# A change to a kernel

A Trainium2 kernel in Tile. Each change is traced through the code before it is run; then its result is given, and at the end why.

## The inputs

From the reference program:

~~~python
D_MODEL = 1024
BATCH = 1
SEQ = 256
DEPTH = 1
HEAD_DIM = 64
SB_HEADS = 8
MB_HEADS = 8
SB_WIDTH = SB_HEADS * HEAD_DIM
MB_WIDTH = MB_HEADS * HEAD_DIM
SB_QBLOCK = 128
MB_BLOCK = 256
MB_TOPK = 3
MB_QCHUNK = 64
REL_BUCKETS = 32
REL_MAX_DIST = 128
IN_WIDTH = 3 * SB_WIDTH + 3 * MB_WIDTH + 2 * D_MODEL
N_EXPERTS = 64
N_GROUPS = 8
TOPK_GROUPS = 4
TOPK_EXPERTS = 8
EXPERT_FF = 256
SHARED_FF = 256
ROUTED_SCALE = 2.5
MOE_ROW_BLOCK = 256
N_MOD = 6
EPS = 1e-6
NEG = -1e30
D_CONV = D_MODEL
CONV_WIDTH = 3
MLA_HEADS = 8
QK_NOPE = 128
QK_ROPE = 64
V_HEAD = 128
Q_LORA = 256
KV_LORA = 128
ROPE_THETA = 10000.0
Q_BLOCK = 128
MEM_LEN = 256
MEM_HEADS = 4
MEM_HEAD_DIM = D_MODEL // MEM_HEADS
N_EXPERTS_2 = 16
EXPERT_FF_2 = 1024
CAPACITY_FACTOR = 2
IN_COLS = 3 * D_CONV + Q_LORA + KV_LORA + QK_ROPE + 2 * D_MODEL
_drawn_inputs = setup_inputs
def setup_inputs(seed=0):
    out = dict(first_inputs(seed))
    for name, value in second_inputs(seed + 1).items():
        if name != "x":
            out[name + "_2"] = value
    return out
def setup_inputs(seed=0):
    import zlib
    import numpy as np
    out = dict(_drawn_inputs(seed))
    spreads = {}
    factors = {'norm_mix_g_2': 2.917,
     'conv_b_2': 4.249,
     'q_norm_g_2': 8.0,
     'kv_norm_g_2': 8.0,
     'b_gate_2': 8.0,
     'norm_mem_g_2': 8.0,
     'norm_memkv_g_2': 8.0,
     'norm_moe_g_2': 10.209,
     'norm_final_g_2': 8.031}
    for name, (base, spread) in spreads.items():
        noise = np.random.default_rng([zlib.crc32(name.encode()), seed]).standard_normal(out[name].shape)
        drawn = base * np.exp(spread * noise) if base else spread * noise
        out[name] = __import__('jax').numpy.asarray(drawn.astype(out[name].dtype))
    for name, factor in factors.items():
        out[name] = (out[name] * factor).astype(out[name].dtype)
    return out
~~~

## The kernel

This version passes the check below. Parts that the changes do not touch are left out, as marked.

~~~python
import math
from collections import deque
from contextlib import ExitStack, nullcontext
import numpy as np
import concourse.bass as bass
import concourse.tile as tile
from concourse import mybir
from concourse.masks import make_identity
F32 = mybir.dt.float32
F32R = mybir.dt.float32r
BF16 = mybir.dt.bfloat16
I32 = mybir.dt.int32
AF = mybir.ActivationFunctionType
ALU = mybir.AluOpType
AX = mybir.AxisListType.X
PSUM = bass.MemoryType.PSUM
DRAM = bass.MemoryType.DRAM
P = 128
T = 256
D = 1024
KD = D // P
EPS = 1e-6
NEG = -1e30
FB = 9
N_EXP = 64
N1, N2 = 4, 36
CAP1, CAP2, CAP4 = 128, 64, 32
def _group_pairs():
# ... lines 29 to 42 stand in the diff
def tap(nc, name, ap):
    if TAP is not None and name in TAP:
        nc.sync.dma_start(TAP[name], ap)
def body(tc, I, out):
    nc = tc.nc
    ctx = ExitStack()
    const = ctx.enter_context(tc.tile_pool(name="const", bufs=1))
    dram = ctx.enter_context(tc.tile_pool(name="dram", bufs=1, space=DRAM))
    banks = {}
    def open_banks(stack, phase, **bufs):
        banks["pool"] = stack.enter_context(tc.tile_pool(name="psum_" + phase, bufs=1, space=PSUM))
        banks["bufs"] = bufs
    def bank(tag="d"):
        return banks["pool"].tile([P, 512], F32, name="ps_" + tag, tag=tag, bufs=banks["bufs"][tag])
    def big(slot, shape, dt, name):
        return const.tile(shape, dt, name=name, tag=f"m{slot}")
    def quarters(slot, name):
        t = big(slot, [P, 4, 512], F32, name)
        n = [0]
        def take():
            n[0] += 1
            return t[:, (n[0] - 1) % 4]
        return take
    lanes = deque()
    def ring_tile():
        w = big(lanes[0], [P, 2048], F32, "w")
        lanes.rotate(-1)
        return w
    def add_lanes(*ids):
        lanes.extend(ids)
    def drop_lanes(*ids):
        for i in ids:
            lanes.remove(i)
    def load(src):
        w = ring_tile()
        w = w[:, :src.shape[-1]]
        nc.sync.dma_start(w, src)
        return w
    def cload(name, shape, dt=F32, eng=None):
        t = const.tile(shape, dt, name="c_" + name)
        (eng or nc.scalar).dma_start(t, I[name])
        return t
    vec = cload("vec", list(I["vec"].shape), eng=nc.sync)
    xT = big(0, [P, KD, T], F32, "xT")
    def col(name, n):
        o = VEC[name]
        return vec[:, o:o + n]
    ident = const.tile([P, P], F32, name="ident")
    make_identity(nc, ident)
# ... lines 92 to 96 left out
    nc.vector.tensor_add(ident2, ident[:, :64], ident[:, 64:])
# ... lines 98 to 103 left out
    before = const.tile([P, T], BF16, name="before")
# ... lines 105 to 110 left out
    def squares(pool, acc, src, ks, scale=None, eng=None):
        for k in ks:
            sq = acc if k == 0 else pool.tile([P, T], F32, name="sq", tag="t1", bufs=5)
            last = nc.scalar.activation(sq, src[:, k], AF.Square, scale=1.0 if scale is None else scale[:, k:k + 1])
# ... lines 115 to 118 left out
        ps = bank("t")
# ... lines 120 to 122 left out
    def rsqrt_of(pool, ms, width, after=None):
# ... lines 124 to 126 left out
        nc.vector.tensor_scalar(m, ms, 1.0 / width, EPS, op0=ALU.mult, op1=ALU.add)
# ... lines 128 to 134 left out
        nc.scalar.activation(y, y, AF.Exp, scale=-0.5)
        t = new("rs1")
        nc.vector.tensor_mul(t, y, y)
        nc.vector.scalar_tensor_tensor(t, t, -0.5, m, op0=ALU.mult, op1=ALU.mult)
        r = pool.tile([P, n], F32, name="rstd", tag="rrow" if n == T else "rs", bufs=2 if n == T else 8)
        nc.vector.scalar_tensor_tensor(r, t, 1.5, y, op0=ALU.add, op1=ALU.mult)
        return r
    def rows(dst, r, tag="t"):
        ps = bank(tag)
        for b in range(2):
            nc.tensor.matmul(ps[:, b * P:(b + 1) * P], r[:, b:b + 1].to_broadcast([P, P]), ident, start=True, stop=True)
        nc.vector.tensor_copy(dst, ps[:, :T])
        return dst
    def order(late, early):
        tc.add_manual_dep(late.ins, early.ins.name,
# ... lines 150 to 163 left out
    def split(src, hi, lo, eng=nc.vector):
        nc.scalar.copy(hi, src)
        eng.tensor_sub(lo, src, hi.bitcast(F32))
# ... lines 167 to 188 left out
    class Split:
        def __init__(self, *slots):
            self.slots = deque(slots)
        def chunk(self, w, nk, ncols, eng=nc.vector):
            hs, ls = [], []
            n2 = max(nk // 2, 1)
            for u in range(nk // n2):
                hl = big(self.slots[0], [P, 2, 1024], F32R, "whl")
                self.slots.rotate(-1)
                hi, lo = hl[:, 0, :n2 * ncols], hl[:, 1, :n2 * ncols]
                split(w[:, u * n2 * ncols:(u + 1) * n2 * ncols], hi, lo, eng)
                hs.append(hi.rearrange("p (k n) -> p k n", k=n2))
                ls.append(lo.rearrange("p (k n) -> p k n", k=n2))
# ... lines 202 to 212 left out
        def tok(self, src, ah, al, ncols, nk, evac, loaded=None, eng=nc.vector):
            hv, lv = self.chunk(load(src) if loaded is None else loaded, nk, ncols, eng)
            for j in range(ncols // 256):
                ps = bank("d").rearrange("p (b n) -> p b n", b=2)
                for k in range(nk):
                    for b in range(2):
                        o = slice(b * P, (b + 1) * P)
# ... lines 220 to 227 left out
    add_lanes(17, 18, 19, 20, 5, 6, 10, 12, 13)
# ... lines 229 to 233 left out
    def ada(ps, u, first, last, pair):
        for half in range(2):
            w = load(I["w_ada"][2 * pair + half]).rearrange("p (k n) -> p k n", k=4)
            for j in range(4):
                mm = nc.tensor.matmul(ps[32 * j:32 * j + 32], scz[:, 4 * half + j, 31 - u:63 - u], w[:, j],
                                 start=(first and half == 0), stop=(last and half == 1),
# ... lines 240 to 260 left out
    for k in range(KD):
        nc.scalar.activation(hm_hi[:, k], hm[:, k], AF.Copy, scale=gm[:, k:k + 1])
        nc.vector.scalar_tensor_tensor(hm_lo[:, k], hm[:, k], gm[:, k:k + 1], hm_hi.bitcast(F32)[:, k],
                                       op0=ALU.mult, op1=ALU.subtract)
# ... lines 265 to 267 left out
    nc.vector.tensor_copy(rmc, rsqrt_of(pa, token_sums(acc), D, last))
    rm = rows(pa.tile([P, T], F32, name="rm"), rmc)
    for k in range(KD):
        nc.gpsimd.tensor_scalar(hm[:, k], hm[:, k], gm[:, k:k + 1], 0.0, op0=ALU.mult, op1=ALU.add)
# ... lines 272 to 287 left out
    r1 = rstd_of(pa, xT, KD, D)
# ... lines 289 to 292 left out
    for i in range(4):
        mm = ada(ps_a, i, i == 0, i == 3, i)
        if i < 3:
            wk.append(load(I["w_mem_kv"][i + 1]))
# ... lines 297 to 301 left out
    bias = big(11, [P, 8, 256], F32, "bias")
    for i in range(4):
        ps = bank("t")
        f = nc.tensor.matmul(ps, flip, relU[:, 2 * i:2 * i + 2].rearrange("p a n -> p (a n)"), start=True, stop=True)
        order(f, mm)
        nc.vector.tensor_copy(bias[:, 2 * i:2 * i + 2].rearrange("p a n -> p (a n)"), ps)
    A1 = pa.tile([P, KD], F32, name="A1")
    nc.vector.scalar_tensor_tensor(A1, mod[:, 1], 1.0, col("norm1_g", KD), op0=ALU.add, op1=ALU.mult)
    h_hi = big(8, [P, KD, T], F32R, "h_hi")
    h_lo = big(9, [P, KD, T], F32R, "h_lo")
    for k in range(KD):
        nc.scalar.activation(xr[:, k], xr[:, k], AF.Identity, scale=A1[:, k:k + 1], bias=mod[:, 0, k:k + 1])
        split(xr[:, k], h_hi[:, k], h_lo[:, k])
    drop_lanes(5, 6, 10, 12, 13)
# ... lines 316 to 327 left out
    def qk_chunk(nm, c, base):
        def evac(j, ps):
            nc.scalar.activation(qk[nm][:, 2 * c:2 * c + 2], ps, AF.Copy, scale=0.125 if nm[0] == "q" else 1.0)
# ... lines 331 to 371 left out
    def scores(lhs, rhs, n, i0, l0, nl, r0, nr, stop=True):
        pss = [bank("s").rearrange("p (h q) -> p h q", q=nr) for _ in range(2)]
        for i in range(n):
            for r in range(2):
                q = slice(64 * r, 64 * r + 64)
# ... lines 377 to 379 left out
    def softplus(ps, nq, name):
# ... lines 381 to 383 left out
        nc.scalar.activation(t, t, AF.Exp, scale=-1.0)
        nc.scalar.activation(t, t, AF.Ln, bias=1.0)
        sp = (keep() if nq == P else spl()).rearrange("p (h q) -> p h q", q=nq)
        nc.vector.scalar_tensor_tensor(sp.rearrange("p h q -> p (h q)"), f, 0.0, t, op0=ALU.max, op1=ALU.add)
# ... lines 388 to 396 left out
    def av(nm, v, j, a0, a1):
        ps = bank("t").rearrange("p (a t) -> p a t", a=2)
# ... lines 399 to 407 left out
        split(ps, oc[nm][0][:, 2 * j:2 * j + 2], oc[nm][1][:, 2 * j:2 * j + 2])
# ... lines 409 to 425 left out
    def mb_p(n, i0, qb):
# ... lines 427 to 429 left out
        for r in range(2):
            s = pa.tile([P, n, nk], F32, name="mb_s", tag="t512", bufs=3)
            nc.vector.tensor_add(s, pss[r], bias[:, 2 * i0 + r:2 * (i0 + n - 1) + r + 1:2, T - nk:])
            m = pa.tile([P, n], F32, name="mb_m", tag="mbm", bufs=4)
            nc.vector.reduce_max(m, s, axis=AX)
            nc.vector.tensor_scalar(m, m, -1.0, 0.0, op0=ALU.mult, op1=ALU.add)
            l = pa.tile([P, n], F32, name="mb_l", tag="mbl", bufs=4)
            for i in range(n):
                nc.scalar.activation(s[:, i], s[:, i], AF.Exp, bias=m[:, i:i + 1], accum_out=l[:, i:i + 1])
            nc.vector.reciprocal(l, l)
            p = (keep() if nk == P else spl()).rearrange("p (h q) -> p h q", h=n)
            for i in range(n):
                nc.gpsimd.tensor_scalar(p[:, i], s[:, i], l[:, i:i + 1], 0.0, op0=ALU.mult, op1=ALU.add)
            ps_.append(p)
# ... lines 444 to 446 left out
    for j in range(2):
        p1 = mb_p(2, 2 * j, 1)
        a0 = []
        for r in range(2):
            ps = bank("t").rearrange("p (h q) -> p h q", h=2)
            for i in range(2):
                nc.tensor.transpose(ps[:, i, :P], p0[r][:, 2 * j + i], ident)
                nc.tensor.transpose(ps[:, i, P:], p1[r][:, i, :P], ident)
            a = aTs().rearrange("p (h q) -> p h q", h=2)
            nc.vector.tensor_copy(a, ps)
            a0.append(a)
        ps = bank("t").rearrange("p (h q) -> p h q", h=4)
        for r in range(2):
            for i in range(2):
                nc.tensor.transpose(ps[:, 2 * r + i], p1[r][:, i, P:], ident)
# ... lines 462 to 464 left out
    add_lanes(10, 12, 13)
# ... lines 466 to 473 left out
    nc.vector.scalar_tensor_tensor(A2, mod[:, 4], 1.0, col("norm2_g", KD), op0=ALU.add, op1=ALU.mult)
    B2 = mod[:, 3]
    ps = bank("t")
    for k in range(KD):
        nc.tensor.matmul(ps[:, :64], B2[:, k:k + 1].to_broadcast([P, P]), wr[:, k], start=(k == 0),
# ... lines 479 to 490 left out
    for c in range(2):
        gts = []
        for u in range(2):
            gts.append(gmb().rearrange("p (a t) -> p a t", a=2))
            g_chunk(gts[u], 4 + 2 * c + u)
        def ev_mb(j, ps):
            k = 4 * c + 2 * j
            nc.vector.tensor_mul(gts[j], ps, gts[j])
            nc.gpsimd.tensor_add(gts[j], gts[j], sg_sb[:, k:k + 2])
            split(gts[j], m_hi[:, k:k + 2], m_lo[:, k:k + 2])
        SP.feat(I["w_branch_mb"][c], oc["mb"][0], oc["mb"][1], 512, 4, ev_mb)
    b2row = big(6, [P, D], F32, "b2row")
    for q in range(2):
        ps = bank("t")
        for k in range(4):
            nc.tensor.matmul(ps[:, k * P:(k + 1) * P], B2[:, 4 * q + k:4 * q + k + 1].to_broadcast([P, P]), ident,
                             start=True, stop=True)
        nc.vector.tensor_copy(b2row[:, q * 512:(q + 1) * 512], ps)
    hx = big(7, [P, KD, T + 1], F32, "hx")
    nc.vector.tensor_copy(hx[:, :, T], B2)
    h2 = hx[:, :, :T]
    acc = pa.tile([P, T], F32, name="acc", tag="acc", bufs=2)
    ps_lg = bank("s")
    for c in range(4):
        def ev_x(j, ps):
            for a in range(2):
                k = 2 * c + a
                nc.vector.scalar_tensor_tensor(xT[:, k], ps[:, a], mod[:, 2, k:k + 1], xT[:, k],
                                               op0=ALU.mult, op1=ALU.add)
        SP.feat(I["w_out"][c], m_hi, m_lo, 256, KD, ev_x)
        squares(pa, acc, xT, (2 * c, 2 * c + 1), eng=nc.vector if c == 3 else nc.gpsimd)
        for k in (2 * c, 2 * c + 1):
            r = 64 * (k % 2)
            nc.tensor.matmul(ps_lg[r:r + 64, :T], wra[:, k], xT[:, k], start=(k < 2), stop=(k >= KD - 2),
                             tile_position=(0, r))
            nc.scalar.activation(h2[:, k], xT[:, k], AF.Copy, scale=A2[:, k:k + 1])
    tap(nc, "x1", xT)
    drop_lanes(10, 12, 13)
    wv = [big(10 + c, [P, 2048], F32, "wv") for c in range(4)]
    for c in range(4):
        nc.sync.dma_start(wv[c], I["w_mem_kv"][4 + c])
    r2 = rsqrt_of(pa, token_sums(acc), D, sig_last[0])
    r2c = const.tile([P, 2], F32, name="r2c")
    nc.gpsimd.tensor_copy(r2c, r2)
    lgT = pa.tile([P, T], F32, name="lgT")
    nc.vector.tensor_copy(lgT, ps_lg[:, :T])
    ps = bank("t").rearrange("p (b e) -> p b e", b=2)
    score = const.tile([P, 2, 64], F32, name="score")
    for b in range(2):
        nc.tensor.matmul(ps[:, b, :64], lgT[:, b * P:(b + 1) * P], ident2, start=True, stop=True)
        nc.vector.scalar_tensor_tensor(score[:, b], ps[:, b, :64], r2[:, b:b + 1], b0, op0=ALU.mult, op1=ALU.add)
    r2row = rows(const.tile([P, T], F32, name="r2row"), r2)
    b1.close()
    b2 = ExitStack()
    open_banks(b2, "b2", d=1, t=2, g=1, u=1, y=2, c=1)
# ... lines 546 to 552 stand in the diff
    for b in range(2):
        for g in range(8):
            nc.vector.max(g8[:, 8 * b + g], choice[:, b, 8 * g:8 * g + 8])
    gs = pm.tile([P, 2, 16], F32, name="gs")
    nc.vector.memset(gs, 4.0 * NEG)
    nc.vector.tensor_add(gs[:, :, :8], g8[:, :, 0].rearrange("p (b g) -> p b g", b=2),
                         g8[:, :, 1].rearrange("p (b g) -> p b g", b=2))
    gt = pm.tile([P, 2, 8], F32, name="gt")
    gr = pm.tile([P, 2, 16], F32, name="gr")
    for b in range(2):
        nc.vector.max(gt[:, b], gs[:, b])
    nc.vector.memset(gt[:, :, 4:], 4.0 * NEG)
    for b in range(2):
        nc.vector.match_replace(gr[:, b], gt[:, b], gs[:, b], 8.0 * NEG)
    gm = pm.tile([P, 2, 8], F32, name="gm")
    nc.vector.tensor_tensor(gm, gr[:, :, :8], gs[:, :, :8], op=ALU.not_equal)
    gn = pm.tile([P, 2, 8], F32, name="gn")
    nc.vector.tensor_scalar(gn, gm, 1.0, -NEG, op0=ALU.subtract, op1=ALU.mult)
    v8 = lambda t: t.rearrange("p b (g e) -> p b g e", g=8)
    bg = lambda t: t[:, :, :, None].to_broadcast([P, 2, 8, 8])
    mc = pm.tile([P, 2, 64], F32, name="mc")
    nc.vector.tensor_mul(v8(mc), v8(choice), bg(gm))
    nc.vector.tensor_add(v8(mc), v8(mc), bg(gn))
    t8 = pm.tile([P, 2, 8], F32, name="t8")
    mr = pm.tile([P, 2, 64], F32, name="mr")
    for b in range(2):
        nc.vector.max(t8[:, b], mc[:, b])
        nc.vector.match_replace(mr[:, b], t8[:, b], mc[:, b], 8.0 * NEG)
    sel = pm.tile([P, 2, 64], F32, name="sel")
    nc.vector.tensor_tensor(sel, mr, mc, op=ALU.not_equal)
    selb = pm.tile([P, 2, 64], BF16, name="selb")
    nc.vector.tensor_copy(selb, sel)
    cc = pm.tile([64, 1], F32, name="cc")
    ps = bank("t").rearrange("p (u e) -> p u e", u=2)
    for b in range(2):
        nc.tensor.matmul(ps[:64, 0, :64], onesb[:, :64], selb[:, b], start=(b == 0), stop=(b == 1))
    for b in range(2):
        count_pe = nc.tensor.matmul(ps[:64, 1, :1], selb[:, b], onesb[:, :1], start=(b == 0), stop=(b == 1))
    nc.vector.tensor_copy(cc, ps[:64, 1, :1])
    crow = pm.tile([64, 64], F32, name="crow")
    nc.vector.tensor_copy(crow, ps[:64, 0, :64])
    gtr = pm.tile([64, 64], F32, name="gtr")
    nc.vector.tensor_scalar(gtr, crow, cc, 0.0, op0=ALU.is_gt, op1=ALU.add)
    same = pm.tile([64, 64], F32, name="same")
    nc.vector.tensor_scalar(same, crow, cc, 0.0, op0=ALU.is_equal, op1=ALU.add)
    nc.gpsimd.affine_select(out=same, in_=same, pattern=[[-1, 64]], base=0, channel_multiplier=1,
                            compare_op=ALU.is_gt, fill=0.0)
# ... lines 600 to 603 left out
    nc.vector.tensor_scalar(perm, iota[:64, :64], pos, 0.0, op0=ALU.is_equal, op1=ALU.add)
# ... lines 605 to 609 left out
    ps = bank("t").rearrange("p (u n) -> p u n", u=2)
    for u in range(2):
        idx_pe = nc.tensor.matmul(ps[:32, u, :64], ec[:, u], perm, start=True, stop=True)
    idx = pm.tile([1, 64], I32, name="idx")
    idx_dve = nc.vector.tensor_copy(idx, ps[:1, 0, :64])
    cso = pm.tile([1, 64], F32, name="cso")
    nc.vector.tensor_copy(cso, ps[:1, 1, :64])
    wt = pm.tile([P, 2, 64], F32, name="wt")
    nc.vector.tensor_mul(wt, score, sel)
    ws = pm.tile([P, 2], F32, name="ws")
    nc.vector.reduce_sum(ws, wt, axis=AX)
    nc.vector.reciprocal(ws, ws)
    for b in range(2):
        nc.vector.tensor_scalar(wt[:, b], wt[:, b], ws[:, b:b + 1], 2.5, op0=ALU.mult, op1=ALU.mult)
    ps = bank("t")
    nc.tensor.matmul(ps[:64, :T], selb[:, 0], before, start=True, stop=False)
    nc.tensor.matmul(ps[:64, P:T], selb[:, 1], before[:, :P], start=False, stop=True)
    ps2 = bank("t").rearrange("p (u t) -> p u t", u=2)
    for b in range(2):
        nc.tensor.transpose(ps2[:64, 0, b * P:(b + 1) * P], sel[:, b], ident)
        nc.tensor.transpose(ps2[:64, 1, b * P:(b + 1) * P], wt[:, b], ident)
    sw = pm.tile([64, 2, T], F32, name="sw")
    nc.vector.tensor_copy(sw, ps2[:64])
    selT, wT = sw[:, 0], sw[:, 1]
    rkT = pm.tile([64, T], F32, name="rkT")
    nc.vector.scalar_tensor_tensor(rkT, ps[:64, :T], 1.0, selT, op0=ALU.add, op1=ALU.mult)
    nc.vector.tensor_scalar(rkT, rkT, 1.0, 0.0, op0=ALU.subtract, op1=ALU.add)
    rkTb = pm.tile([64, T], BF16, name="rkTb")
    nc.vector.tensor_copy(rkTb, rkT)
    over = pm.tile([1, 64], F32, name="over")
    nc.vector.tensor_tensor(over, cso, caprow, op=ALU.is_gt)
    flag = pm.tile([1, 1], F32, name="flag")
    nc.vector.reduce_max(flag, over, axis=AX)
    flagi = pm.tile([1, 1], I32, name="flagi")
    nc.vector.tensor_copy(flagi, flag)
    ps = bank("t").rearrange("p (u b n) -> p u b n", u=2, b=2)
    for b in range(2):
        nc.tensor.matmul(ps[:, 0, b, :64], rkT[:, b * P:(b + 1) * P], perm, start=True, stop=True)
        nc.tensor.matmul(ps[:, 1, b, :64], wT[:, b * P:(b + 1) * P], perm, start=True, stop=True)
    rkS = pm.tile([P, 2, 64], F32, name="rkS")
    nc.vector.tensor_copy(rkS, ps[:, 0, :, :64])
    wS = pm.tile([P, 2, 64, 2], F32R, name="wS")
    nc.scalar.copy(wS[:, :, :, 0], ps[:, 1, :, :64])
    nc.vector.tensor_sub(wS[:, :, :, 1], ps[:, 1, :, :64], wS.bitcast(F32)[:, :, :, 0])
    capc = pm.tile([64, 1], F32, name="capc")
    lt = pm.tile([64, 2], F32, name="lt")
    nc.vector.tensor_scalar(lt[:, 0:1], pos, float(N1), float(CAP1 - CAP2), op0=ALU.is_lt, op1=ALU.mult)
    nc.vector.tensor_scalar(lt[:, 1:2], pos, float(N1 + N2), float(CAP2 - CAP4), op0=ALU.is_lt, op1=ALU.mult)
    nc.vector.tensor_add(capc, lt[:, 0:1], lt[:, 1:2])
    nc.vector.tensor_scalar(capc, capc, float(CAP4), 0.0, op0=ALU.add, op1=ALU.add)
    wov = pm.tile([64, T], F32, name="wov")
# ... lines 661 to 679 stand in the diff
                if u == 0:
# ... lines 681 to 705 stand in the diff
                ps = bank("d")
                for k in range(KD):
                    nc.tensor.matmul(ps[:, :256], hm[:, k, b * P:(b + 1) * P], w[:, k], start=(k == 0),
                                     stop=(k == KD - 1))
# ... lines 710 to 716 stand in the diff
            for a in range(2):
                o = (2 * j + a) * P
                for f in range(2):
                    nc.tensor.matmul(ps[:, a], w[:, f, o:o + P], sgl[:, f], start=(f == 0), stop=(f == 1))
            nc.vector.tensor_add(y1[:, 2 * j:2 * j + 2], ps, y1[:, 2 * j:2 * j + 2])
    add_lanes(16)
    xgs, yys = deque((3, 4)), deque((14, 15))
    def eload(tensor, reg, half):
        w = ring_tile()
        src = tensor[bass.ds(reg, 1)] if half is None else tensor[bass.ds(reg, 1), half]
# ... lines 727 to 733 stand in the diff
            for b in range(2):
                nc.vector.tensor_tensor(
# ... lines 736 to 741 stand in the diff
            ps = bank("g").rearrange("p (a s) -> p a s", a=2)
            for a in range(2):
                k = 2 * q + a
                for b in range(2):
                    m = G[:, b].rearrange("p g s -> p (g s)")
                    nc.tensor.matmul(ps[:, a], ht_hi[:, b, k * P:(k + 1) * P], m, start=(b == 0), stop=False)
                    nc.tensor.matmul(ps[:, a], ht_lo[:, b, k * P:(k + 1) * P], m, start=False, stop=(b == 1))
            nc.scalar.copy(xg[:, 2 * q:2 * q + 2], ps)
        for g, (i0, n) in enumerate(groups):
            expert_group(i0, n, G[:, :, g], xg[:, :, g * P:(g + 1) * P])
    def expert_group(i0, n, G, xg):
        cap = P // n
        tp = lambda j: dict(tile_position=(0, cap * j)) if n > 1 else {}
        regs, first = [], []
        for j in range(n):
            with tc.issue_after(issued[-8]) if len(issued) >= 8 else nullcontext():
                regs.append(nc.sync.value_load(idx[0:1, i0 + j:i0 + j + 1], min_val=0, max_val=63))
            first.append(eload(I["w_gu"], regs[j], 0))
        ps = bank("t")
        for j in range(n):
            c = permb[:, i0 + j:i0 + j + 1]
            nc.tensor.matmul(ps[cap * j:cap * (j + 1), :T],
                             bass.AP(tensor=c.tensor, offset=c.offset, ap=[c.ap[0], [0, cap]]), rkTb,
                             start=True, stop=True, **tp(j))
        S = pe.tile([P, T], F32R, name="S", tag="S")
        nc.vector.tensor_scalar(S, ps[:, :T], slotc(n), 0.0, op0=ALU.is_equal, op1=ALU.add)
        ps = bank("t")
        for b in range(2):
            nc.tensor.matmul(ps[:, :2 * n], G[:, b], wS[:, b, i0:i0 + n].rearrange("p e u -> p (e u)"),
                             start=(b == 0), stop=(b == 1))
        wsl = pe.tile([P, 1], F32, name="wsl", tag="wsl")
        if n > 1:
            wm = pe.tile([P, 2 * n], F32, name="wm", tag="wm")
            nc.vector.tensor_mul(wm, ps[:, :2 * n], own(n))
            nc.vector.reduce_sum(wsl, wm, axis=AX)
        else:
            nc.vector.reduce_sum(wsl, ps[:, :2], axis=AX)
        pg = bank("u")
        for half in range(2):
            ws = [w.rearrange("p (k n) -> p k n", k=4)
                  for w in (first if half == 0 else [eload(I["w_gu"], r, 1) for r in regs])]
            for k in range(4):
                for j in range(n):
                    nc.tensor.matmul(pg[cap * j:cap * (j + 1)], xg[:, 4 * half + k, cap * j:cap * (j + 1)],
                                     ws[j][:, k], start=(half == 0 and k == 0), stop=(half == 1 and k == 3),
                                     **tp(j))
        sl = pe.tile([P, 256], F32, name="sl", tag="sl")
        nc.scalar.activation(sl, pg[:, :256], AF.Silu)
        act = pe.tile([P, 256], F32, name="act", tag="act")
        nc.vector.scalar_tensor_tensor(act, pg[:, 256:], wsl, sl, op0=ALU.mult, op1=ALU.mult)
        pt = bank("t")
        for f in range(2):
            nc.tensor.transpose(pt[:, f * P:(f + 1) * P], act[:, f * P:(f + 1) * P], ident)
        aT = pe.tile([P, 2, P], F32, name="aT2", tag="aT2")
        nc.scalar.copy(aT.rearrange("p f s -> p (f s)"), pt[:, :256])
        wd = [eload(I["w_down_e"], r, None).rearrange("p (f n) -> p f n", f=2) for r in regs]
        yy = big(yys[0], [P, 2, D], F32R, "yy")
        yys.rotate(1)
        yh, yl = yy[:, 0], yy[:, 1]
        for h in range(2):
            py = bank("y")
            for f in range(2):
                for j in range(n):
                    nc.tensor.matmul(py[cap * j:cap * (j + 1)], aT[:, f, cap * j:cap * (j + 1)],
                                     wd[j][:, f, h * 512:(h + 1) * 512], start=(f == 0), stop=(f == 1), **tp(j))
            split(py, yh[:, h * 512:(h + 1) * 512], yl[:, h * 512:(h + 1) * 512])
        for q in range(KD // 2):
            ps = bank("c").rearrange("p (a t) -> p a t", a=2)
            for a in range(2):
                k = 2 * q + a
                nc.tensor.matmul(ps[:, a], yh[:, k * P:(k + 1) * P], S, start=True, stop=False)
                nc.tensor.matmul(ps[:, a], yl[:, k * P:(k + 1) * P], S, start=False, stop=True)
            if i0 == GROUP_PAIRS[0][0][0]:
# ... lines 815 to 831 stand in the diff
            wc = pe.tile([P, 2], F32, name="wc", tag="wsl2")
            nc.sync.dma_start(wc, wov_d[bass.ds(e, 1)].rearrange("e (b p) -> p (e b)", p=P))
            ws = [eload(I["w_gu"], e, half).rearrange("p (k n) -> p k n", k=4) for half in range(2)]
            wd = eload(I["w_down_e"], e, None).rearrange("p (f n) -> p f n", f=2)
            aT = pe.tile([P, 2, T], F32, name="aTf", tag="yy")
            for b in range(2):
                pg = bank("u")
                for k in range(KD):
                    nc.tensor.matmul(pg, h2[:, k, b * P:(b + 1) * P], ws[k // 4][:, k % 4],
                                     start=(k == 0), stop=(k == KD - 1))
                sl = pe.tile([P, 256], F32, name="slf", tag="sl")
                nc.scalar.activation(sl, pg[:, :256], AF.Silu)
                act = pe.tile([P, 256], F32, name="actf", tag="act")
                nc.vector.scalar_tensor_tensor(act, pg[:, 256:], wc[:, b:b + 1], sl, op0=ALU.mult, op1=ALU.mult)
                pt = bank("t").rearrange("p (f s) -> p f s", f=2)
                for f in range(2):
                    nc.tensor.transpose(pt[:, f, :P], act[:, f * P:(f + 1) * P], ident)
                nc.vector.tensor_copy(aT[:, :, b * P:(b + 1) * P], pt[:, :, :P])
            for q in range(KD // 2):
                ps = bank("c").rearrange("p (a t) -> p a t", a=2)
                for a in range(2):
                    k = 2 * q + a
                    for f in range(2):
                        nc.tensor.matmul(ps[:, a], wd[:, f, k * P:(k + 1) * P], aT[:, f], start=(f == 0),
                                         stop=(f == 1))
# ... lines 857 to 863 stand in the diff
    open_banks(b3, "b3", d=2, s=3, t=3)
    drop_lanes(2, 10, 11, 12, 13, 20)
    SP = Split(3, 4, 14)
    pb = b3.enter_context(tc.tile_pool(name="pb", bufs=1))
    cos2 = pb.tile([P, T], F32, name="cos2")
    nc.gpsimd.dma_start(cos2, I["cos"])
    sin2 = pb.tile([P, T], F32, name="sin2")
    nc.gpsimd.dma_start(sin2, I["sin"])
    fg = col("final_g", KD)
    fgm = pb.tile([P, KD], F32, name="fgm")
    nc.vector.tensor_mul(fgm, fg, col("norm_mix_g", KD))
    h_hi = big(8, [P, KD, T], F32R, "h_hi")
    h_lo = big(9, [P, KD, T], F32R, "h_lo")
    def scaled_split(k, g):
        nc.scalar.activation(h_hi[:, k], xT[:, k], AF.Copy, scale=g[:, k:k + 1])
        nc.vector.scalar_tensor_tensor(h_lo[:, k], xT[:, k], g[:, k:k + 1], h_hi.bitcast(F32)[:, k],
                                       op0=ALU.mult, op1=ALU.subtract)
    for k in range(KD):
        nc.vector.scalar_tensor_tensor(xT[:, k], y1[:, k], mod[:, 5, k:k + 1], xT[:, k], op0=ALU.mult, op1=ALU.add)
        scaled_split(k, fgm)
    acc, acc2 = [pb.tile([P, T], F32, name="acc", tag="acc", bufs=2) for _ in range(2)]
    squares(pb, acc, xT, range(KD))
    last = squares(pb, acc2, xT, range(KD), scale=fg, eng=nc.vector)
    r1 = rsqrt_of(pb, token_sums(acc), D, last)
    m2 = pb.tile([P, 2], F32, name="m2")
    nc.vector.tensor_mul(m2, r1, r1)
    nc.vector.tensor_mul(m2, m2, token_sums(acc2))
    r12 = rsqrt_of(pb, m2, D)
    nc.vector.tensor_mul(r12, r12, r1)
    r12r = rows(pb.tile([P, T], F32, name="r12r"), r12)
    rb = r12r[:, None, :].to_broadcast([P, 2, T])
    def rope(dst, ps, n, cs, sn):
        sw = t512().rearrange("p (a t) -> p a t", a=2)[:, :n]
        for q in range(4):
            o = 32 * (q ^ 1)
            (nc.scalar.copy if q % 2 else nc.vector.tensor_copy)(sw[32 * q:32 * q + 32], ps[o:o + 32])
        nc.vector.tensor_mul(dst, ps, cs[:, None, :].to_broadcast([P, n, T]))
        nc.gpsimd.tensor_mul(sw, sw, sn[:, None, :].to_broadcast([P, n, T]))
        nc.gpsimd.tensor_add(dst, dst, sw)
    t512 = quarters(7, "t512")
    tsm = quarters(2, "tsm")
    cq = tsm().rearrange("p (a t) -> p a t", a=2)
    SP.feat(I["w_in2"][12], h_hi, h_lo, 256, KD, lambda j, ps: nc.vector.tensor_mul(cq, ps, rb))
    ckv = pb.tile([P, 1, T], F32, name="ckv")
    krT = pb.tile([P, 1, T], F32, name="krT")
    cosr = pb.tile([P, T], F32, name="cosr")
    nc.gpsimd.tensor_mul(cosr, cos2, r12r)
# ... lines 911 to 920 left out
    def conv():
        for c in range(4):
            s = slice(2 * c, 2 * c + 2)
# ... lines 924 to 926 left out
            def ev_v(j, ps):
# ... lines 928 to 930 left out
                for a in range(2):
# ... lines 932 to 934 left out
                    nc.scalar.activation(y, vp[:, a, 1:T + 1], AF.Identity, scale=cw(1),
                                         bias=col("conv_b", KD)[:, k:k + 1])
                    nc.vector.scalar_tensor_tensor(y, vp[:, a, 0:T], cw(0), y, op0=ALU.mult, op1=ALU.add)
                    nc.vector.scalar_tensor_tensor(y, vp[:, a, 2:T + 2], cw(2), y, op0=ALU.mult, op1=ALU.add)
                nc.gpsimd.tensor_mul(yc, yc, rb)
            def ev_gb(j, ps):
                nc.vector.tensor_mul(yc, ps, yc)
                split(yc, c_hi[:, s], c_lo[:, s])
# ... lines 943 to 950 left out
    for _ in range(2):
        next(cv)
    def low_norm(src, g, nk, width, into):
        r = rstd_of(pb, src, nk, width)
        for k in range(nk):
            hk = pb.tile([P, T], F32, name="hk", tag="t1", bufs=5)
            nc.vector.scalar_tensor_tensor(hk, src[:, k], g[:, k:k + 1], r, op0=ALU.mult, op1=ALU.mult)
            split(hk, into[0][:, k], into[1][:, k])
# ... lines 959 to 966 left out
    v_ml = big(13, [P, 2, D], F32, "v_ml")
# ... lines 968 to 977 left out
    def softmax(pool, ps, scale):
        m = pool.tile([P, 2], F32, name="sm_m", tag="smm", bufs=4)
        nc.vector.reduce_max(m, ps, axis=AX)
        nc.vector.tensor_scalar(m, m, -scale, 0.0, op0=ALU.mult, op1=ALU.add)
        l = pool.tile([P, 2], F32, name="sm_l", tag="sml", bufs=4)
        p = tsm().rearrange("p (b n) -> p b n", b=2)
        for b in range(2):
            nc.scalar.activation(p[:, b], ps[:, b], AF.Exp, bias=m[:, b:b + 1], scale=scale,
                                 accum_out=l[:, b:b + 1])
        nc.vector.reciprocal(l, l)
        for b in range(2):
            nc.gpsimd.tensor_scalar(p[:, b], p[:, b], l[:, b:b + 1], 0.0, op0=ALU.mult, op1=ALU.add)
        return p
    def flipped(p):
        pt = bank("t").rearrange("p (c q) -> p c q", c=2)
        for c in range(2):
            for b in range(2):
                nc.tensor.transpose(pt[:, c, b * P:(b + 1) * P], p[:, b, c * P:(c + 1) * P], ident)
# ... lines 996 to 998 left out
    for h in range(8):
        ps = bank("s").rearrange("p (b n) -> p b n", b=2)
        r = slice(64 * (h % 2), 64 * (h % 2) + 64)
# ... lines 1002 to 1010 left out
        split(po[:, :T], o_hi[:, h], o_lo[:, h])
    for _ in cv:
        pass
    r1r = rows(pb.tile([P, T], F32, name="r1r"), r1)
    for k in range(KD):
        nc.vector.scalar_tensor_tensor(xT[:, k], xT[:, k], fg[:, k:k + 1], r1r, op0=ALU.mult, op1=ALU.mult)
    tap(nc, "xmid", xT)
    m_hi = big(11, [P, KD, T], F32R, "m_hi")
    m_lo = big(12, [P, KD, T], F32R, "m_lo")
    add_lanes(13)
    for c in range(4):
        s = slice(2 * c, 2 * c + 2)
        gc_, gm_ = [t512().rearrange("p (a t) -> p a t", a=2) for _ in range(2)]
        def ev_sg(dst, c0):
            def f(j, ps):
                nc.vector.tensor_mul(dst, ps, rb)
                for a in range(2):
                    nc.scalar.activation(dst[:, a], dst[:, a], AF.Sigmoid,
                                         bias=col("b_gate", 16)[:, c0 + a:c0 + a + 1])
# ... lines 1030 to 1032 left out
        def ev_m(j, ps):
            nc.vector.tensor_mul(gm_, ps, gm_)
            nc.gpsimd.tensor_add(gm_, gm_, gc_)
            split(gm_, m_hi[:, s], m_lo[:, s])
# ... lines 1037 to 1040 left out
    add_lanes(7, 20)
# ... lines 1042 to 1051 left out
    tap(nc, "x3", xT)
    add_lanes(11, 12)
    rm = rsqrt_of(pb, token_sums(acc), D, last)
# ... lines 1055 to 1059 left out
        ps = bank("s").rearrange("p (b n) -> p b n", b=2)
# ... lines 1061 to 1065 left out
    def mem_out(h, p):
        a = flipped(p)
        po = bank("t").rearrange("p (u q) -> p u q", u=2)
        for u in range(2):
            for c in range(2):
                nc.tensor.matmul(po[:, u], mem_v[:, c, (2 * h + u) * P:(2 * h + u + 1) * P], a[:, c],
                                 start=(c == 0), stop=(c == 1))
        split(po, om_hi[:, 2 * h:2 * h + 2], om_lo[:, 2 * h:2 * h + 2])
# ... lines 1074 to 1090 left out
    for c in range(4):
# ... lines 1092 to 1095 left out
        for k in (2 * c, 2 * c + 1):
            nc.scalar.activation(h3[:, k], xT[:, k], AF.Copy, scale=col("norm_moe_g", KD)[:, k:k + 1])
# ... lines 1098 to 1100 left out
    tap(nc, "x4", xT)
    r3 = const.tile([P, 2], F32, name="r3")
    nc.vector.tensor_copy(r3, rsqrt_of(pb, token_sums(acc), D))
# ... lines 1104 to 1107 left out
    ps = bank("t").rearrange("p (b e) -> p b e", b=2)
    lg2 = const.tile([P, 2, E2], F32, name="lg2")
    for b in range(2):
        nc.tensor.matmul(ps[:, b, :E2], lgT[:, b * P:(b + 1) * P], ident4, start=True, stop=True)
        nc.vector.tensor_scalar(lg2[:, b], ps[:, b, :E2], r3[:, b:b + 1], 0.0, op0=ALU.mult, op1=ALU.add)
# ... lines 1113 to 1115 left out
    pm = b4.enter_context(tc.tile_pool(name="pm2", bufs=1))
    pe = b4.enter_context(tc.tile_pool(name="pe2", bufs=2))
    add_lanes(3, 4, 14, 6)
    mx = pm.tile([P, 2], F32, name="mx")
    nc.vector.reduce_max(mx, lg2, axis=AX)
    nc.vector.tensor_scalar(mx, mx, -1.0, 0.0, op0=ALU.mult, op1=ALU.add)
    aff = pm.tile([P, 2, E2], F32, name="aff")
    sm = pm.tile([P, 2], F32, name="sm")
    for b in range(2):
        nc.scalar.activation(aff[:, b], lg2[:, b], AF.Exp, bias=mx[:, b:b + 1], accum_out=sm[:, b:b + 1])
    nc.vector.reciprocal(sm, sm)
    for b in range(2):
        nc.vector.tensor_scalar(aff[:, b], aff[:, b], sm[:, b:b + 1], 0.0, op0=ALU.mult, op1=ALU.add)
    ps = bank("t")
    for b in range(2):
        nc.tensor.transpose(ps[:E2, b * P:(b + 1) * P], aff[:, b], ident)
# ... lines 1132 to 1145 left out
    nc.vector.tensor_tensor_scan(rkT, selT, zero, 0.0, op0=ALU.add, op1=ALU.add)
    nc.vector.tensor_mul(rkT, rkT, selT)
    nc.vector.tensor_scalar(rkT, rkT, 1.0, 0.0, op0=ALU.subtract, op1=ALU.add)
# ... lines 1149 to 1151 left out
    nc.vector.tensor_copy(identb, ident[:E2, :E2])
    ps = bank("t").rearrange("p (b e) -> p b e", b=2)
    for b in range(2):
        nc.tensor.transpose(ps[:, b, :E2], rkT[:, b * P:(b + 1) * P], ident[:E2, :E2])
    rkS = pm.tile([P, 2, E2], F32, name="rkS2")
    nc.vector.tensor_copy(rkS, ps[:, :, :E2])
    G = big(15, [P, 2, E2, C2E], F32R, "G2")
    for b in range(2):
        nc.vector.tensor_tensor(G[:, b], iota[:, None, :C2E].to_broadcast([P, E2, C2E]),
                                rkS[:, b, :, None].to_broadcast([P, E2, C2E]), op=ALU.is_equal)
    Gf = G.rearrange("p b e s -> p b (e s)")
# ... lines 1163 to 1165 left out
    ps = bank("t").rearrange("p (q n) -> p q n", q=4)
# ... lines 1167 to 1175 left out
    ps = bank("t").rearrange("p (e q) -> p e q", e=4)
    for e in range(4):
        rep = pm.tile([P, 4, 32], F32, name=f"rep{e}")
        nc.vector.tensor_copy(rep, ident[:, None, 32 * e:32 * e + 32].to_broadcast([P, 4, 32]))
# ... lines 1180 to 1182 left out
    ht_hi = big(8, [P, 2, D], F32R, "ht2_hi")
    ht_lo = big(9, [P, 2, D], F32R, "ht2_lo")
    for b in range(2):
        for q in range(2):
            ps = bank("t")
            for k in range(4):
                nc.tensor.transpose(ps[:, k * P:(k + 1) * P], h3[:, 4 * q + k, b * P:(b + 1) * P], ident)
            o = slice(q * 512, (q + 1) * 512)
            nc.scalar.activation(ht_hi[:, b, o], ps, AF.Copy, scale=r3[:, b:b + 1])
            nc.vector.scalar_tensor_tensor(ht_lo[:, b, o], ps, r3[:, b:b + 1], ht_hi.bitcast(F32)[:, b, o],
                                           op0=ALU.mult, op1=ALU.subtract)
    xga, xgb = big(5, [P, 4, 512], F32, "xga"), big(10, [P, 4, 512], F32, "xgb")
    xg = [(xga, xgb)[k // 4][:, k % 4] for k in range(KD)]
    for k in range(KD):
        ps = bank("g")
        for b in range(2):
            nc.tensor.matmul(ps, ht_hi[:, b, k * P:(k + 1) * P], Gf[:, b], start=(b == 0), stop=False)
            nc.tensor.matmul(ps, ht_lo[:, b, k * P:(k + 1) * P], Gf[:, b], start=False, stop=(b == 1))
        (nc.scalar.copy if k % 2 else nc.vector.tensor_copy)(xg[k], ps)
    add_lanes(8, 9, 1)
    y2 = big(2, [P, KD, T], F32, "y2")
    for e in range(E2):
        ps = bank("t")
# ... lines 1206 to 1209 left out
        nc.vector.tensor_scalar(S, ps[:, :T], slotc(4), 0.0, op0=ALU.is_equal, op1=ALU.add)
# ... lines 1211 to 1219 left out
        nc.vector.scalar_tensor_tensor(act, pg[:, 256:], wsl[:, e % 4, e // 4:e // 4 + 1], sl,
                                       op0=ALU.mult, op1=ALU.mult)
        pt = bank("t").rearrange("p (f s) -> p f s", f=2)
        for f in range(2):
            nc.tensor.transpose(pt[:, f, :P], act[:, f * P:(f + 1) * P], ident)
        aT = pe.tile([P, 2, P], F32, name="aT2", tag="aT2")
        nc.scalar.copy(aT, pt[:, :, :P])
        py = bank("y")
# ... lines 1228 to 1236 left out
        split(py[:, :256], yh, yl)
        for q in range(4):
            ps = bank("c").rearrange("p (a t) -> p a t", a=2)
            r = slice(32 * q, 32 * q + 32)
# ... lines 1241 to 1251 left out
    r = rstd_of(pm, xT, KD, D, table=True, fast=True)
    of = big(10, [P, KD, T], F32, "of")
    for k in range(KD):
        nc.vector.scalar_tensor_tensor(of[:, k], xT[:, k], col("norm_final_g", KD)[:, k:k + 1], r,
                                       op0=ALU.mult, op1=ALU.mult)
# ... lines 1257 to 1284 left out
def layout(inp):
# ... lines 1286 to 1289 left out
    def addv(name, a):
        VEC[name] = sum(c.shape[1] for c in cols)
        cols.append(a)
# ... lines 1293 to 1325 left out
    o["w_down2"] = np.ascontiguousarray(
        _perm_out(g["w_exp_down_2"][0]).reshape(16, 4, 2, P, D).transpose(0, 1, 3, 2, 4)).reshape(16, 4, P, 2 * D)
# ... lines 1328 to 1341 left out
    o["w_down_e"] = np.ascontiguousarray(
        _perm_out(g["w_down_e"][0]).reshape(N_EXP, 2, P, D).transpose(0, 2, 1, 3)).reshape(N_EXP, P, 2 * D)
    o["w_gate_sh"] = _chunks(g["w_gate_sh"][0], KD, 256, True)[0]
    o["w_up_sh"] = _chunks(g["w_up_sh"][0], KD, 256, True)[0]
    o["w_down_sh"] = _chunks(_perm_out(g["w_down_sh"][0]), 2, D, False)[0]
    o["vec"] = np.ascontiguousarray(np.concatenate(cols, axis=1))
    wa = g["w_ada"][0].reshape(D, 6, P, KD).swapaxes(-1, -2).reshape(D, 6 * D)
# ... lines 1349 to 1360 left out
def kernel(**inputs):
# ... lines 1362 to 1372 left out
    return np.ascontiguousarray(y.reshape(D, T).T)[None]
~~~

## The check

Each version is built for the chip and then run in the instruction-level simulator with its race detector on. The run must end, and the outputs must be finite and agree with the reference within bounds. A version can fail by a data race, a semaphore race, a deadlock, NaN or inf, wrong values, a read of memory that it has not written, or a refusal by the build. The simulator fills memory that was never written with NaN and refuses most reads of bytes that still belong to an earlier tile. Tile gives a tile its slot at its first write; tiles of one tag take their slots in the order in which the code first writes them, while other ready work may be reordered; a deadlock over slots is found when the kernel is built. The race detector takes semaphore waits and drains, with what follows from them, as order. Queue order serves between TensorE's matmuls and transposes, except in the row-tile case below; on another engine it does not order a compute instruction's write after an earlier compute instruction's read, whatever the distance. It also counts as data races, when nothing orders them, two engines on one PSUM bank and 32-partition quadrant, reads included; two matmuls from different row tiles of one tiling mode into one bank and quadrant; and two Pool instructions in which different Q7 cores both read or both write the same 16 partitions, the cores being counted from each operand's start partition. A wait on an engine's compute instruction covers its earlier compute instructions. Most reads of SBUF or PSUM bytes last written under another tensor's name are refused, padding included.

## Change 1, to the kernel above

~~~diff
--- before.py
+++ after.py
@@ -29,14 +29,12 @@
     s = [(i, 1) for i in range(N1)]
     p = [(N1 + 2 * i, 2) for i in range(N2 // 2)]
     q = [(N1 + N2 + 4 * i, 4) for i in range((N_EXP - N1 - N2) // 4)]
-    half = len(p) // 4
-    out = [[p.pop(0), p.pop(0)] for _ in range(half)]
+    out = []
     while s or p or q:
-        g = []
-        for lst in (q, s) if q and s else (p, q) if p and q else (p, p):
-            if lst:
-                g.append(lst.pop(0))
-        out.append(g)
+        for lst in ((p, p), (q, s if s else p) if q else (p, p)):
+            g = [l.pop(0) for l in lst if l]
+            if g:
+                out.append(g)
     return out
 GROUP_PAIRS = _group_pairs()
 TAP = None
@@ -546,7 +544,23 @@
     pm = b2.enter_context(tc.tile_pool(name="pm", bufs=1))
     pe = b2.enter_context(tc.tile_pool(name="pe", bufs=2))
     y1 = big(6, [P, KD, T], F32, "y1")
+    raws = []
+    for b in range(2):
+        for q in range(2):
+            ps = bank("cdug"[2 * b + q])
+            for k in range(4):
+                nc.tensor.transpose(ps[:, k * P:(k + 1) * P], h2[:, 4 * q + k, b * P:(b + 1) * P], ident)
+            raws.append(ps)
     score_act = nc.scalar.activation(score, score, AF.Sigmoid)
+    ht_hi = big(8, [P, 2, D], F32R, "ht_hi")
+    ht_lo = big(9, [P, 2, D], F32R, "ht_lo")
+    for b in range(2):
+        for q in range(2):
+            s = slice(q * 512, (q + 1) * 512)
+            t = pe.tile([P, 512], F32, name="htt", tag="yy")
+            nc.scalar.activation(t, raws[2 * b + q], AF.Copy, scale=r2c[:, b:b + 1])
+            nc.gpsimd.tensor_add(t, t, b2row[:, s])
+            split(t, ht_hi[:, b, s], ht_lo[:, b, s], nc.gpsimd)
     choice = pm.tile([P, 2, 64], F32, name="choice")
     nc.vector.tensor_add(choice, score, rbias[:, None, :].to_broadcast([P, 2, 64]))
     g8 = pm.tile([P, 16, 8], F32, name="g8")
@@ -661,19 +675,23 @@
     nc.vector.scalar_tensor_tensor(wov, rkT, capc, wT, op0=ALU.is_ge, op1=ALU.mult)
     wov_d = dram.tile([64, T], F32, name="wov_d")
     nc.gpsimd.dma_start(wov_d, wov)
-    sgl = pe.tile([P, 2, T], F32, name="sgl", tag="yy")
-    bc = pe.tile([P, 4], F32, name="bc", tag="bc")
+    shared = []
     for u, nm in enumerate(("w_gate_sh", "w_up_sh")):
         w = load(I[nm]).rearrange("p (k n) -> p k n", k=KD)
         for a in range(2):
-            with tc.issue_after(count_pe.ins) if u else nullcontext():
-                with tc.issue_after(idx_pe.ins) if u and a else nullcontext():
+            with tc.issue_after(count_pe.ins) if u or a else nullcontext():
+                with tc.issue_after(idx_pe.ins) if u else nullcontext():
                     ps = bank(("y", "y", "c", "d")[2 * u + a])
                     for k in range(KD):
                         nc.tensor.matmul(ps[:, :T + 1], w[:, k, a * P:(a + 1) * P], hx[:, k], start=(k == 0),
                                          stop=(k == KD - 1))
-            with tc.issue_after(idx_dve.ins), tc.issue_after(score_act.ins):
-                b = bc[:, 2 * u + a:2 * u + a + 1]
+            shared.append(ps)
+    def shared_act():
+        sgl = pm.tile([P, 2, T], F32, name="sgl")
+        for u in range(2):
+            for a in range(2):
+                ps = shared[2 * u + a]
+                b = pm.tile([P, 1], F32, name=f"bc{u}{a}")
                 nc.vector.tensor_copy(b, ps[:, T:T + 1])
                 t = pe.tile([P, T], F32, name="sgt", tag="act")
                 nc.vector.tensor_mul(t, ps[:, :T], r2row)
@@ -681,25 +699,11 @@
                     nc.scalar.activation(sgl[:, a], t, AF.Silu, bias=b)
                 else:
                     nc.vector.scalar_tensor_tensor(sgl[:, a], t, b, sgl[:, a], op0=ALU.add, op1=ALU.mult)
-    ht_hi = big(8, [P, 2, D], F32R, "ht_hi")
-    ht_lo = big(9, [P, 2, D], F32R, "ht_lo")
-    for b in range(2):
-        for q in range(2):
-            ps = bank("t")
-            for k in range(4):
-                nc.tensor.transpose(ps[:, k * P:(k + 1) * P], h2[:, 4 * q + k, b * P:(b + 1) * P], ident)
-            with tc.issue_after(idx_dve.ins), tc.issue_after(score_act.ins):
-                s = slice(q * 512, (q + 1) * 512)
-                t = pe.tile([P, 512], F32, name="htt", tag="yy")
-                nc.vector.scalar_tensor_tensor(t, ps, r2c[:, b:b + 1], b2row[:, s], op0=ALU.mult, op1=ALU.add)
-                split(t, ht_hi[:, b, s], ht_lo[:, b, s])
-    for k in range(KD):
-        nc.gpsimd.tensor_mul(h2[:, k], h2[:, k], r2row)
-        with tc.issue_after(score_act.ins):
-            nc.scalar.activation(h2[:, k], h2[:, k], AF.Identity, bias=B2[:, k:k + 1])
-    tap(nc, "h2", h2)
-    mem_v = big(5, [P, 2, D], F32, "mem_v")
+        return sgl
+    mem_v = None
     def values():
+        nonlocal mem_v
+        mem_v = big(5, [P, 2, D], F32, "mem_v")
         for c in range(4):
             w = wv[c].rearrange("p (k n) -> p k n", k=KD)
             for b in range(2):
@@ -710,7 +714,7 @@
                 nc.scalar.activation(mem_v[:, b, 256 * c:256 * c + 256], ps[:, :256], AF.Copy, scale=rmc[:, b:b + 1])
                 yield
     vals = values()
-    def shared_down():
+    def shared_down(sgl):
         w = load(I["w_down_sh"]).rearrange("p (f n) -> p f n", f=2)
         for j in range(4):
             ps = bank("d").rearrange("p (a t) -> p a t", a=2)
@@ -727,7 +731,7 @@
         issued.append(nc.sync.dma_start(w, src.rearrange("e p n -> p (e n)")).ins)
         return w
     issued = []
-    def expert_pair(groups):
+    def slots(groups):
         G = pe.tile([P, 2, 2, P], F32R, name="G", tag="G")
         for g, (i0, n) in enumerate(groups):
             cap = P // n
@@ -736,6 +740,8 @@
                     G[:, b, g].rearrange("p (e s) -> p e s", e=n),
                     iota[:, None, :cap].to_broadcast([P, n, cap]),
                     rkS[:, b, i0:i0 + n, None].to_broadcast([P, n, cap]), op=ALU.is_equal)
+        return G
+    def expert_pair(groups, G):
         xg = big(xgs[0], [P, KD, 2 * P], F32, "xg")
         xgs.rotate(1)
         for q in range(KD // 2):
@@ -815,17 +821,27 @@
                 nc.vector.tensor_copy(y1[:, 2 * q:2 * q + 2], ps)
             else:
                 nc.vector.tensor_add(y1[:, 2 * q:2 * q + 2], ps, y1[:, 2 * q:2 * q + 2])
+    G = slots(GROUP_PAIRS[0])
+    sgl = shared_act()
+    add_lanes(5, 4, 15)
     for i, gp in enumerate(GROUP_PAIRS[:FB]):
-        expert_pair(gp)
+        expert_pair(gp, G)
         if i == 0:
-            shared_down()
+            drop_lanes(5, 4, 15)
+            shared_down(sgl)
         else:
             next(vals, None)
         if i in (3, 5, 7):
             add_lanes(10 + (i - 3) // 2)
+        if i + 1 < FB:
+            G = slots(GROUP_PAIRS[i + 1])
     for _ in vals:
         pass
     add_lanes(13, 2)
+    for k in range(KD):
+        nc.gpsimd.tensor_mul(h2[:, k], h2[:, k], r2row)
+        nc.scalar.activation(h2[:, k], h2[:, k], AF.Identity, bias=B2[:, k:k + 1])
+    tap(nc, "h2", h2)
     fl = nc.values_load(flagi[0:1, 0:1], min_val=0, max_val=1)
     with tc.If(fl > 0):
         with tc.For_i(0, 64, 1) as e:
@@ -857,7 +873,7 @@
                 nc.vector.tensor_add(y1[:, 2 * q:2 * q + 2], ps, y1[:, 2 * q:2 * q + 2])
     del issued[:]
     for gp in GROUP_PAIRS[FB:]:
-        expert_pair(gp)
+        expert_pair(gp, slots(gp))
     tap(nc, "y1", y1)
     b2.close()
     b3 = ExitStack()
~~~

### Trace

1. The hunks, in order.
- `_group_pairs`: a new order of expert groups.
- After `y1`: 16 transposes of `h2` into banks `"cdug"` (`raws`). `ht_hi`/`ht_lo` (slots 8, 9) move up. `htt` (tag `yy`) is built on ScalarE and GpSimd from `r2c` and `b2row`.
- Shared expert: the matmuls stay, with banks y, y, c, d kept in `shared`. Evacuation moves into `shared_act`, and `sgl` and `bc{u}{a}` move to `pm`.
- The old `ht` block and the `h2` rescale leave. `mem_v` (slot 5) is allocated inside `values`.
- `shared_down` takes `sgl`.
- `slots` splits the `G` build (tag `G`, 2 buffers) from `expert_pair`.
- Main loop: lanes 5, 4, 15 are added for pair 0, `G` is built ahead, and the `h2` rescale lands before the `If`.
- The tail calls `slots(gp)`.

2. Grouping. There are 4 s, 18 p and 6 q groups.
- The tuple `((p, p), (q, s if s else p) if q else (p, p))` is rebuilt each trip.
- Trips 1 to 4 give [p,p], [q,s]. Trips 5 and 6 give [p,p], [q,p], which leaves 18 − 8 − 6 = 4 p. Trip 7 gives [p,p], [p,p].
- That is 14 pairs, each of two groups, with all 28 groups covered.
- Pair 0 is (4,2), (6,2), so `GROUP_PAIRS[0][0][0]` = 4 is still the first group executed and the `tensor_copy` into `y1` comes first.

3. Raw banks. `2*b+q` = 0..3 picks c, d, u, g, one buffer each, with four transposes of 128 fp32 columns per bank. Each bank is read only by `nc.scalar.activation(t, raws[...], AF.Copy, scale=r2c...)`, so no second engine reads it. The activation needs its bank's transposes, `r2c`, written before `b1.close()`, and a `yy` slot. The shared matmuls reuse c and d later in code.

4. `htt`. Four tiles rotate over two `yy` slots, and `sgl` no longer holds one. `gpsimd.tensor_add(t, t, b2row[:, s])` has SBUF operands, all starting at partition 0. `eng.tensor_sub(lo, src, hi.bitcast(F32))` on GpSimd writes a float32r tile. The Trainium skill does not say whether GpSimd may write float32r. This stays open. The value is `raw*r2 + B2` as before, taken from the unscaled `h2`.

5. Slot 6. Does `y1` overwrite `b2row` too early? Both carry tag `m6`, `b2row` is first written earlier, and `y1` is first written in group (4,2). That write waits for the four `b2row` reads, which depend on nothing from the experts.

6. `issue_after`. The gate matmul with a=1 follows `count_pe`, and the up matmuls follow `idx_pe`. Both are created earlier in code and use `t` banks, which VectorE frees without any shared-expert result. `shared_act` is traced after all four matmul groups and before pair 0 takes y, c or d. Its reads of `hx` results see unscaled data, because the rescale now comes last.

7. Lanes before pair 0. 17, 18, 19, 20 remain from line 228, `add_lanes(16)` gives five, and `add_lanes(5, 4, 15)` gives eight. Lines left out could alter this set; the later `drop_lanes(2, 10, 11, 12, 13, 20)` shows 20 is still present.
- Ring loads since the last drop at five lanes: gate and up, two rotations. The three new lanes are appended at the end: [a, b, c, d, 16, 5, 4, 15].
- Group (4,2) loads `first` ×2 (a, b), half 1 ×2 (c, d), and `wd` ×2 (16, 5).
- Group (6,2) loads `first` ×2 (4, 15), half 1 (a, b), and `wd` (c, d).

8. Slot 4 against `xg`. `xgs = deque((3, 4))`: pair 0 takes 3, and `rotate(1)` gives slot 4 to pair 1. The ring tile on 4 is written and read by the `pg` matmuls of group (6,2), all traced before `xg` of pair 1 is created. The `xg` write waits for those matmuls only.

9. Slot 15 against `yy`. `yys = deque((14, 15))`: group (4,2) takes 14, and group (6,2) takes 15.
- The ring tile on 15 is `first[1]` of group (6,2). Its last reader is the half 0, k=3, j=1 matmul into `pg`.
- `yy` on 15 is first written by `split(py, ...)` of the same group, which already depends on `pg` through `act` and `aT`. The ring tile is released before `yy` needs the slot.
- Had `wd` landed on 15, the h=1 matmuls would read it after the h=0 split. With the two `y` banks those matmuls could still finish without the split, so no cycle would arise there either.

10. Slot 5 against `mem_v`. `wd[1]` of group (4,2) sits on 5. `values()` is a generator, so `big(5, ...)` runs at the first `next(vals, None)`, at i=1, after `drop_lanes(5, 4, 15)`. `nonlocal mem_v` rebinds the name that `mem_out` reads later. Earlier tenants of slots 4, 5 and 15 are in lines left out; they belong to the phase before `b1.close()`.

11. `wv` lanes. `vals` yields once per (c, b): i=1,2 cover c=0, i=3,4 cover c=1, i=5,6 cover c=2, i=7,8 cover c=3. Lane 10 joins at i=3, 11 at i=5 and 12 at i=7, each after its chunk is read. Lane 13 joins after the drain. `shared_down` loads after the drop, from five lanes.

12. `G` ahead. G0 is built before pair 0, and G(i+1) is traced after pair i, so at most two are live in two buffers. At i=8, `i + 1 < FB` is false, so no `G` crosses the `If`.

13. Overflow. Pairs 0 to 8 run before the `If`, which only adds into `y1`, already written. `wov` depends on `capc` by sorted position, not on pair order. Caps 128, 64, 32 still match n = 1, 2, 4. The fallback reads `h2` after the moved rescale, whose writes Tile orders after the transposes and shared matmuls. `add_lanes(13, 2)` is untouched.

14. Space, per partition.
- `pm` gains `sgl`, 2×256×4 = 2048 bytes, plus four small padded tiles.
- `pe` loses `bc`; tag `yy` stays at 2048 bytes through `htt` and `aTf`.
- 21 slots of about 8 KiB give about 168 KiB; the rest of `const` is left out, so the total cannot be formed.
- PSUM stays at 1+2+1+1+2+1 = 8 banks.

15. Weighing. No printed line gives a race, a slot cycle or a wrong value. The open points are the GpSimd write to float32r and the 2 KiB growth of `pm`, either of which would show as a build refusal. The riskiest new access is the ring load into slot 15. It is closed by its last read in the `pg` matmuls coming before `split(py, yh..., yl...)` writes `yy`. The forecast is a pass.

Verdict before the run: it passes the check (chance of passing: 66 in 100).

### Result

The version passed the check.

## Why change 1 passed

A near version read memory that it had not written, or went out of bounds:

~~~text
RuntimeError: Attempt to read data for sbuf tensor G_6814 (id: 700) accessed memory that's potentially conflicting with
  - G_6238 (line 733, 
~~~

From that version to this one:

~~~diff
--- before.py
+++ after.py
@@ -22,5 +22,5 @@
 EPS = 1e-6
 NEG = -1e30
-FB = 8
+FB = 9
 N_EXP = 64
 N1, N2 = 4, 36
@@ -32,7 +32,9 @@
     out = []
     while s or p or q:
-        for lst in ((p, p), (q, s if s else p)):
-            out.append([l.pop(0) for l in lst if l])
-    return [g for g in out if g]
+        for lst in ((p, p), (q, s if s else p) if q else (p, p)):
+            g = [l.pop(0) for l in lst if l]
+            if g:
+                out.append(g)
+    return out
 GROUP_PAIRS = _group_pairs()
 TAP = None
~~~

The weak spot is the new `_group_pairs`. `slots` writes `G[:, b, g]` only for the groups that a pair holds. The gather in `expert_pair` reads both halves whatever the count: `m = G[:, b].rearrange("p g s -> p (g s)")`. So every entry of `GROUP_PAIRS` must hold two groups. This rule comes from the code; the refusal of stale bytes is the check's rule, seen in the message.

With 4 s, 18 p and 6 q groups, six trips leave 4 p and no q. The clause `if q else (p, p)` makes trip 7 give [p,p], [p,p], so there are 14 full pairs.

The near version kept `(q, s if s else p)` with q empty. Trip 7 gave [p,p] and the single [(36,2)], and trip 8 gave [(38,2)]. For a single, `G[:, :, 1]` is never written, and the slot still holds an earlier tile of the two-buffer tag `G`. That matches `G_6814` conflicting with `G_6238`. The message does not name the reader; it is likely the gather matmul of [(36,2)].

The same gather stands in the passing kernel, whose old order also gave 14 full pairs. The stale half feeds only `xg` columns that no `expert_group` takes, so harm on a chip is unlikely (not run).

The trace in hindsight. The forecast was right. Step 2 decided it with "14 pairs, each of two groups", though it did not say that the gather reads both halves of `G`. Step 15 ranked slot 15 as riskiest instead.

Step 7 is false in "since the last drop at five lanes": `add_lanes(16)` comes after the gate and up loads, so its own count gives four lanes then. Its list of eight is unaffected.

Steps 7 and 10 rested on left-out lines, for the lane set and for the earlier tenants of slots 4, 5 and 15.

The build accepted the GpSimd float32r write of step 4 and the space of step 14; that write on a chip is not run.

To carry over. When a change reorders a list of work groups, run the generator to its last trip and count the members of each entry. Compare that count with every consumer that reads a fixed-width tile filled per member, as the gather does with both halves of `G`.
